# A change to a kernel

A Trainium2 kernel in raw Bass. Each change is traced through the code before it is run; then its result is given, and at the end why.

## The inputs

From the reference program:

~~~python
D_MODEL = 1024
BATCH = 1
SEQ = 256
DEPTH = 2
HEAD_DIM = 64
LRU_WIDTH = D_MODEL // 2
LRU_BLOCKS = LRU_WIDTH // HEAD_DIM
SB_HEADS = D_MODEL // 256
FOX_HEADS = D_MODEL // 256
SB_WIDTH = SB_HEADS * HEAD_DIM
FOX_WIDTH = FOX_HEADS * HEAD_DIM
D_MIX = LRU_WIDTH + SB_WIDTH + FOX_WIDTH
CONV_WIDTH = 4
LRU_C = 8.0
D_FF = 2816
Q_BLOCK = 128
N_SUB = 3
EPS = 1e-6
SPLIT_SIZES = (LRU_WIDTH, LRU_WIDTH,
               SB_WIDTH, SB_WIDTH, SB_WIDTH,
               FOX_WIDTH, FOX_WIDTH, FOX_WIDTH,
               FOX_HEADS)
N_IN = sum(SPLIT_SIZES)
SPLIT_POINTS = tuple(int(v) for v in np.cumsum(SPLIT_SIZES)[:-1])
CHUNK = 64
NEG_INF = -1e30
N_MIXERS = 4
GROUP_W = D_MODEL // N_MIXERS
D_MIX_2 = N_MIXERS * GROUP_W
POOL_WINDOWS = (2, 4, 8, 16)
N_POOL_GROUPS = len(POOL_WINDOWS)
POOL_GROUP = GROUP_W // N_POOL_GROUPS
CA_HEADS = GROUP_W // HEAD_DIM
CA_LEFT_CHUNKS = 8
CA_MAX_REL = 256
CA_REL_SIZE = CHUNK + CA_MAX_REL
SA_HEADS = GROUP_W // HEAD_DIM
def setup_inputs(seed=0):
    out = dict(first_inputs(seed))
    for name, value in second_inputs(seed + 1).items():
        if name != "x":
            out[name + "_2"] = value
    return out
def setup_inputs(seed=0):
    import zlib
    import numpy as np
    out = dict(_drawn_inputs(seed))
    spreads = {}
    factors = {'b_rgate': 8.0,
     'b_igate': 8.0,
     'g_mix_2': 3.311,
     'pool_scale_2': 4.66,
     'ca_rel_2': 2.877,
     'mla_g_cq_2': 8.0,
     'mla_g_ckv_2': 7.61,
     'g_group_2': 4.321,
     'g_ffn_2': 4.576}
    for name, (base, spread) in spreads.items():
        noise = np.random.default_rng([zlib.crc32(name.encode()), seed]).standard_normal(out[name].shape)
        drawn = base * np.exp(spread * noise) if base else spread * noise
        out[name] = jnp.asarray(drawn.astype(out[name].dtype))
    for name, factor in factors.items():
        out[name] = (out[name] * factor).astype(out[name].dtype)
    return out
~~~

## The kernel

This version passes the check below. Parts that the changes do not touch are left out, as marked.

~~~python
from contextlib import ExitStack
import numpy as np
import concourse.bass as bass
from concourse import mybir
F32 = mybir.dt.float32
F32R = mybir.dt.float32r
ALU = mybir.AluOpType
ACT = mybir.ActivationFunctionType
AX = mybir.AxisListType
D = 1024
S = 256
KD = 8
# ... lines 13 to 22 left out
LNEXP = "natural_log_exp_and_others"
def columns(spec):
    at, out = 0, {}
    for name, n in spec:
        out[name] = at
        at += n
    return out, at
CONST_SPEC = [("ident", 128), ("ones", 128), ("eps", 1), ("one", 1), ("bd", 128), ("ntri", 128), ("partner", 96), ("rev", 128), ("cos", 256), ("sin", 256),
              ("cnt", 512), ("causal", 128), ("nones", 128), ("chunk", 256), ("sbpos", 128), ("sb01", 128),
              ("onehot", 320)]
CONST, NCONST = columns(CONST_SPEC)
FIRST = CONST["bd"]
VEC_SPEC = [("c", 8), ("c2", 8), ("gfinal", 8), ("t5", 4)]
for _l in range(2):
    VEC_SPEC += [(f"bada{_l}", 72), (f"gnorm{_l}", 24), (f"convw{_l}", 16), (f"convb{_l}", 4), (f"br{_l}", 4),
                 (f"bi{_l}", 4), (f"lam{_l}", 4), (f"gmix{_l}", 8), (f"gqk{_l}", 2), (f"bf{_l}", 1),
                 (f"bmod{_l}", 48), (f"g2mix{_l}", 8), (f"gcq{_l}", 2), (f"gckv{_l}", 1),
                 (f"ggroup{_l}", 8), (f"gffn{_l}", 8), (f"wf{_l}", 32)]
VEC, NVEC = columns(VEC_SPEC)
SUBS = [("ffn", 0, 0), ("mix1", 0, 1), ("ffn", 0, 2), ("ffn", 1, 0), ("mix1", 1, 1), ("ffn", 1, 2),
        ("mix2", 0, 0), ("ffn", 0, 1), ("mix2", 1, 0), ("ffn", 1, 1)]
NSUB = len(SUBS)
NTICK = {"ffn": 33, "mix1": 14, "mix2": 14}
FIRST_ADA = 8
ADA_N = (21, 3, 20, 20, 3, 20, 3, 20, 2, 0)
NADA = 120
FFN_AT = {n: j for j, n in enumerate(n for n in range(NSUB) if SUBS[n][0] == "ffn")}
ATT0 = {1: 0, 4: 2, 6: 4, 8: 10}
# ... lines 51 to 60 stand in the diff
    if SUBS[n][0] == "ffn":
        at = [q for q in halves if q * NTICK["ffn"] // len(halves) == t]
    else:
        at = [q for q in halves if ADA_AT[SUBS[n][0]][q // 2] == t]
    return [(first + q // 2, q % 2) for q in at]
def build(nc, A):
    ctx = ExitStack()
    with ctx:
        def sb(name, shape, dtype=F32):
            return ctx.enter_context(nc.sbuf_tensor(name, shape, dtype))
        def sem(name):
            return ctx.enter_context(nc.semaphore(name))
        PS = ctx.enter_context(nc.psum_tensor("PS", [128, 8, 512], F32))
        ring = sb("ring", [128, NSLOT, SLOT])
        X = sb("X", [128, KD, S])
        HH = sb("HH", [128, KD, S], F32R)
        HL = sb("HL", [128, KD, S], F32R)
        WH = sb("WH", [128, NSPLIT, HALF], F32R)
        WL = sb("WL", [128, NSPLIT, HALF], F32R)
        WFH = sb("WFH", [128, 2, 32], F32R)
        WFL = sb("WFL", [128, 2, 32], F32R)
        SQ = sb("SQ", [128, KD, S])
        CN = sb("CN", [128, NCONST])
        VC = sb("VC", [128, NVEC])
        MOD = sb("MOD", [128, 240])
        AB = sb("AB", [128, 96])
        SM_ = sb("SMALL", [128, 160])
        R = sb("R", [128, S])
# ... lines 89 to 98 left out
        s_hi, s_lo, s_half = sem("s_hi"), sem("s_lo"), sem("s_half")
# ... lines 100 to 107 left out
        s_proj = sem("s_proj")
# ... lines 109 to 123 left out
        s_o, s_oss, s_od, s_ot, s_oh, s_ol = (sem("s_" + k) for k in ("o", "oss", "od", "ot", "oh", "ol"))
        s_op2, s_xp = sem("s_op2"), sem("s_xp")
# ... lines 126 to 140 left out
        for n, (kind, l, j) in enumerate(SUBS):
            UNIT0.append(len(units))
            if kind == "mix1":
                units += [(A[f"win{l}"][i], HALF) for i in range(8)] + [(A[f"winv{l}"][i], HALF) for i in range(2)]
                units += [(A[f"wout{l}"][i], HALF) for i in range(4)]
            elif kind == "mix2":
# ... lines 147 to 153 left out
        loads = [("ada", i) for i in range(FIRST_ADA)] + [("unit", 0)]
        for n in range(NSUB):
            for t in range(NTICK[SUBS[n][0]]):
                if UNIT0[n] + t + 1 < len(units):
                    loads.append(("unit", UNIT0[n] + t + 1))
                loads += [("ada", i) for i, j in ada_halves(n, t) if j == 0]
        place = {load: p for p, load in enumerate(loads)}
        def ada_source(i):
            return (f"ada{i // 36}", i % 36) if i < 72 else (f"mod{(i - 72) // 24}", (i - 72) % 24)
# ... lines 163 to 238 left out
        OT = [SQ[:, 4 + i, :] for i in range(4)]
        OUT = SCR[:, 0:2048].rearrange("p (t d) -> p t d", t=2)
        stat = [SM_[:, 32 + 16 * i:48 + 16 * i] for i in range(4)]
        spl = SM_[:, 96:112]
        ca = SM_[:, 0:16]
        def ca_of(j):
            return SM_[:, j:j + 1]
        cb = SM_[:, 16:32]
        def softmax_of(t):
            return v3(P_SM[t], 4)
        def softmax2_of(a, t):
            n = 128 * (t + 1)
            return P2_SM[a % 2][:, 0:4 * n].rearrange("p (h k) -> p h k", h=4)
        def score_bank(n, b, t):
            w = 128 * (t + 1)
            return PS[:, b:b + t + 1, :].rearrange("p a s -> p (a s)").rearrange("p (h k) -> p h k", h=4)
        def depth_of(n):
            return NF if SUBS[n][0] == "ffn" else KD
        def down_half(n):
            return 2 * UNIT0[n + 1] - KD * depth_of(n) // 8
        def ends_in(n, u):
            kt = depth_of(n)
            return [c for c in range(KD) if (kt * c + kt - 1) // 16 == u]
        def summed(n, c):
            last = depth_of(n) * (c + 1) - 1
            if last % 8 == 7:
                return s_half, down_half(n) + last // 8 + 1
            return s_op, 6 * FFN_AT[n] + c + 1 - (c > 3)
# ... lines 267 to 276 stand in the diff
            return f"gmix{SUBS[n][1]}" if SUBS[n][0] == "mix1" else f"ggroup{SUBS[n][1]}"
        block = ctx.enter_context(nc.Block())
        @block.sync
        def _(e):
            e.dma_start(VC[:, :], A["vecs"]).then_inc(s_vec, 16)
            e.dma_start(CN[:, 0:FIRST], A["consts"][:, 0:FIRST]).then_inc(s_const, 16)
            e.dma_start(x_rows, A["x"].rearrange("(t p) d -> p t d", p=128)).then_inc(s_xload, 16)
            for p, (kind, i) in enumerate(loads):
                if p >= NSLOT:
                    was, j = loads[p - NSLOT]
                    if was == "ada":
                        e.wait_ge(s_mod, j + 1)
                    else:
                        e.wait_ge(s_lo, 2 * j + 2)
                if kind == "ada":
                    name, j = ada_source(i)
                    e.dma_start(ring[:, p % NSLOT, :], A[name][j]).then_inc(s_slot[p % NSLOT], 16)
                else:
                    source, n = units[i]
                    e.dma_start(ring[:, p % NSLOT, 0:2 * n], source).then_inc(s_slot[p % NSLOT], 16)
                if p == 14:
                    e.dma_start(CN[:, FIRST:], A["consts"][:, FIRST:]).then_inc(s_const_rest, 16)
            for t in range(2):
                for g in range(2):
                    e.wait_ge(s_proj, 40 + 2 * t + g + 1)
                    e.dma_start(A["out"][128 * t:128 * t + 128, 512 * g:512 * g + 512],
                                OUT[:, t, 512 * g:512 * g + 512]).then_inc(s_out, 16)
            e.wait_ge(s_out, 64)
        @block.gpsimd
        def _(e):
# ... lines 307 to 317 left out
            for n, (kind, l, _) in enumerate(SUBS):
                if kind == "mix1":
                    e.wait_ge(s_hl, 8 * n + 1)
                    e.dma_start(SW1[:, :], A[f"gates{l}"]).then_inc(s_gates, 16)
                if kind == "mix2":
# ... lines 323 to 346 left out
        def _(e):
# ... lines 348 to 374 left out
            def columns(n, u, b, freed, between=None):
                if freed:
                    e.wait_ge(s_proj, PROJ0[n] + freed)
                cols(2 * UNIT0[n] + 2 * u, n, PS[:, b, 0:256], u == 0)
                if between:
                    between()
                cols(2 * UNIT0[n] + 2 * u + 1, n, PS[:, b, 256:512], False)
            def tokens(n, u, b, freed, between):
                e.wait_ge(s_proj, PROJ0[n] + freed)
                for i in range(2):
                    h = 2 * UNIT0[n] + 2 * u + i
                    wh, wl = (v3(w, 4) for w in half_of(h))
                    e.wait_ge(s_hi, h + 1)
                    for t in range(2):
                        out, q = PS[:, b, 256 * t:256 * t + 256], slice(128 * t, 128 * t + 128)
                        for k in range(4):
                            mm(out, HH[:, 4 * i + k, q], wh[:, k, :], start=i == 0 and t == 0 and k == 0, stop=False, skip=True)
                            mm(out, HL[:, 4 * i + k, q], wh[:, k, :], start=False, stop=False, skip=True)
                    e.wait_ge(s_lo, h + 1)
                    for t in range(2):
                        out, q = PS[:, b, 256 * t:256 * t + 256], slice(128 * t, 128 * t + 128)
                        for k in range(4):
                            last = mm(out, HH[:, 4 * i + k, q], wl[:, k, :], start=False, stop=i == 1 and k == 3, skip=True)
                    last.then_inc(s_half, 1)
                    if i == 0:
                        between()
            def turned_out(n, o):
                e.wait_ge(s_od, o + 1)
                if o > OUT0[n]:
                    e.wait_ge(s_ol, o)
                for c in range(2):
# ... lines 406 to 412 stand in the diff
                    if r == 0 and c >= 2:
                        e.wait_ge(s_xp, m8 + c - 1)
                    if r == 1 and c in (2, 3):
                        e.wait_ge(s_xp, m8 + c + 5)
                    if r == 1 and c >= 4:
                        e.wait_ge(s_x, 8 * n + c - 3)
                    for j, k in enumerate(ks):
                        i = len(ks) * c + j
                        h = hr + i // 8
                        wh, wl = (v3(w, KD) for w in half_of(h))
                        if i % 8 == 0:
                            e.wait_ge(s_hi, h + 1)
                        if c == 0 and SUBS[n][0] == "mix1" and k < 4:
                            e.wait_ge(s_gnl, 4 * SUBS[n][1] + k + 1)
                        elif c == 0:
                            e.wait_ge(s_ol, tile_ready(n, k))
                        mm(out, wh[:, i % 8, :], YH[:, k, :], start=j == 0, stop=False)
                        mm(out, wh[:, i % 8, :], YL[:, k, :], start=False, stop=False)
                        if i % 8 == 0:
                            e.wait_ge(s_lo, h + 1)
                        last = mm(out, wl[:, i % 8, :], YH[:, k, :], start=False, stop=j == len(ks) - 1)
                        if i % 8 == 7:
                            last.then_inc(s_half, 1)
                        elif j == len(ks) - 1:
                            last.then_inc(s_op2, 1)
                    for step in between.get(c, ()):
                        step()
            def out_proj(n, xh, xl, ready):
                kt = depth_of(n)
                h0 = down_half(n)
# ... lines 443 to 474 left out
            def mixer1(n):
                l = SUBS[n][1]
                a0, r0, p0, o0 = ATT0[n], TR0[n], PROJ0[n], OUT0[n]
# ... lines 478 to 494 left out
                def head_sums():
                    e.wait_ge(s_fxsq, l + 1)
                    e.wait_ge(s_fabs, l + 1)
                    for k in range(4):
                        last = mm(PS[:, 6 + k // 2, 256 * (k % 2):256 * (k % 2) + 256], bd, v3(FSQ, 4)[:, k, :])
                    last.then_inc(s_fxss, 1)
# ... lines 501 to 510 left out
                def fox_turn(t):
                    e.wait_ge(s_aex, a0 + t + 1)
                    for kt in range(t + 1):
                        r = t + kt
                        if r == 1:
                            e.wait_ge(s_gnr, l + 1)
                        if r == 2:
                            e.wait_ge(s_apt, r0 + 1)
                        for h in range(4):
                            last = e.transpose(PS[:, 6 + r % 2, 128 * h:128 * h + 128], softmax_of(t)[:, h, 128 * kt:128 * kt + 128], ident)
                        last.then_inc(s_atr, 1)
                def fox_values():
                    e.wait_ge(s_apt, r0 + 3)
                    e.wait_ge(s_proj, p0 + 9)
# ... lines 525 to 530 left out
                def stick_scores(p):
                    e.wait_ge(s_aex, a0 + p + 1)
                    for h in (2 * p, 2 * p + 1):
                        z = PS[:, 2 + h, 0:384]
                        mm(z[:, 0:256], SBK[:, h, 0:128], SBQ[:, p, :], start=True, stop=False, skip=True)
                        last = mm(z[:, 256:384], SBK[:, h, 128:256], SBQ[:, p, 128:256], start=False, stop=False, skip=True)
                    last.then_inc(s_z, 1)
# ... lines 538 to 541 left out
                        mm(c, ntri, s_, start=False, stop=False, skip=True)
                        mm(c[:, 128:256], nones, s_[:, 256:384], start=False, stop=False, skip=True)
                        last = mm(v3(c, 3)[:, 0:3:2, :], ident,
                                  const("sbpos").rearrange("p (o k) -> p o k", o=1).to_broadcast([128, 2, 128]),
                                  start=False, stop=True, skip=True)
                    last.then_inc(s_cum, 1)
                def stick_values(t):
                    e.wait_ge(s_ze, 2 * l + 2)
                    e.wait_ge(s_proj, p0 + 10)
                    for h in range(4):
                        for kt in range(t + 1):
                            q = 128 * (t + kt)
                            last = mm(PS[:, 2 + t, 64 * h:64 * h + 64], SBL[h // 2][:, h % 2, q:q + 128], SBV[:, kt, 64 * h:64 * h + 64],
                                      start=kt == 0, stop=kt == t)
                    last.then_inc(s_spv, 1)
                def recurrence_sums():
                    e.wait_ge(s_gnsq, l + 1)
                    for k in range(4):
                        last = mm(PS[:, 7, 0:256], ones, GT[:, k, :], start=k == 0, stop=k == 3)
                    last.then_inc(s_gnss, 1)
                def beside_sbv():
                    fox_turn(1)
                    stick_scores(1)
                    stick_sums(0)
                columns(n, 0, 0, 0)
                columns(n, 1, 1, 0)
                columns(n, 2, 0, 1, lambda: (gate(0), gate(1)))
                columns(n, 3, 1, 2, lambda: (gate(2), gate(3)))
# ... lines 570 to 576 stand in the diff
                e.wait_ge(s_fsel, 32)
# ... lines 578 to 597 stand in the diff
                    sum_square(n + 1, c)
            def bias_of_distance():
                mm(PS[0:4, 0, 0:320], VC[0:32, VEC["t5"]:VEC["t5"] + 4], const("onehot", None, 32)).then_inc(s_t5mm, 1)
            def mixer2(n):
                l = SUBS[n][1]
                h0 = 2 * UNIT0[n]
                a0, r0, p0, o0 = ATT0[n], TR0[n], PROJ0[n], OUT0[n]
                def latent(u, b, freed):
                    e.wait_ge(s_proj, p0 + freed)
                    out = PS[:, b, 0:256]
                    for i in range(2):
                        h = h0 + 2 * u + i
                        wh, wl = (v3(w, 4) for w in half_of(h))
                        e.wait_ge(s_hi, h + 1)
                        for k in range(4):
                            mm(out, wh[:, k, :], HH[:, 4 * i + k, :], start=i == 0 and k == 0, stop=False)
                            mm(out, wh[:, k, :], HL[:, 4 * i + k, :], start=False, stop=False)
                        e.wait_ge(s_lo, h + 1)
                        for k in range(4):
                            last = mm(out, wl[:, k, :], HH[:, 4 * i + k, :], start=False, stop=i == 1 and k == 3)
                        last.then_inc(s_half, 1)
                def index_scores(t, g):
                    m = 128 * (t + 1)
                    per = 512 // m
                    u = 6 * l + (g if t == 0 else 2 + g)
                    if u >= 6 * l + 2:
                        e.wait_ge(s_relu, u - 1)
                    for j in range(per):
# ... lines 626 to 708 left out
                def attend(a, t, r, o, of):
                    e.wait_ge(s_apt, r)
                    if o > o0:
                        e.wait_ge(s_o, o)
# ... lines 713 to 717 left out
                def pooled(t, o):
                    e.wait_ge(s_poolw, 32 * (l + 1))
                    e.wait_ge(s_pmix, l + 1)
                    e.wait_ge(s_o, o)
# ... lines 722 to 730 left out
                columns(n, 0, 0, 0)
                columns(n, 1, 1, 0)
                columns(n, 2, 0, 1)
                columns(n, 3, 1, 2)
                e.wait_ge(s_proj, p0 + 3)
# ... lines 736 to 742 left out
                e.wait_ge(s_proj, p0 + 4)
# ... lines 744 to 748 left out
                columns(n, 5, 1, 4, beside_saq)
                latent_sums()
                columns(n, 6, 0, 5, lambda: (keys(), values_of_latent()))
# ... lines 752 to 764 left out
                def beside_cak():
                    pooled(1, o0 + 3)
                    turn(a0 + 2, 0, r0 + 3)
                    turned_out(n, o0 + 1)
                    attend(a0 + 2, 0, r0 + 4, o0 + 4, of_sa)
                    turned_out(n, o0 + 2)
                    sa_score(a0 + 3, 1)
                columns(n, 7, 1, 6, beside_caq)
                attend(a0, 0, r0 + 1, o0, of_mla)
                tokens(n, 8, 0, 7, beside_cav)
                attend(a0 + 1, 1, r0 + 3, o0 + 2, of_mla)
                turned_out(n, o0)
                columns(n, 9, 1, 8, beside_cak)
                turned_out(n, o0 + 3)
                turn(a0 + 3, 1, r0 + 4)
                turned_out(n, o0 + 4)
                e.wait_ge(s_toe_ca, 64 * (l + 1))
                e.wait_ge(s_proj, p0 + 10)
# ... lines 783 to 787 left out
                turned_out(n, o0 + 5)
                out_round(n, 0, {
                    1: (lambda: turned_out(n, o0 + 6),),
                    2: (lambda: turn(a0 + 5, 1, r0 + 7),),
                    4: (lambda: attend(a0 + 5, 1, r0 + 9, o0 + 7, of_ca),),
                    6: (lambda: turned_out(n, o0 + 7),),
# ... lines 794 to 812 left out
            for n, (kind, l, _) in enumerate(SUBS):
                if n == 1:
                    e.wait_ge(s_const_rest, 16)
                if kind == "mix1":
                    mixer1(n)
                elif kind == "mix2":
# ... lines 819 to 832 left out
        def _(e):
# ... lines 834 to 840 left out
            def hi(u):
                if u >= len(units):
                    return
                w = units[u][1]
                e.wait_ge(*landed(("unit", u)))
                for i in (2 * u, 2 * u + 1):
                    if i >= NSPLIT:
                        e.wait_ge(s_half, i - NSPLIT + 1)
                    e.activation(half_of(i)[0], slot_of(("unit", u))[:, w * (i % 2):w * (i % 2) + w], ACT.Copy).then_inc(s_hi, 1)
# ... lines 850 to 861 left out
            def down(n):
                for u in range(NTICK[SUBS[n][0]])[-depth_of(n) // 2:]:
                    hi(UNIT0[n] + u + 1)
                    for c in ends_in(n, u - (NTICK[SUBS[n][0]] - depth_of(n) // 2)):
                        e.wait_ge(s_x, 8 * n + c + 1)
                        square(n + 1, c)
            def ffn(n):
                j = FFN_AT[n]
                for f in range(NF):
                    hi(UNIT0[n] + f + 1)
# ... lines 872 to 883 left out
            def tile_scale(n, o):
                ss, rs = SM_[:, 112 + o % 2:113 + o % 2], SM_[:, 114 + o % 2:115 + o % 2]
                e.wait_ge(s_o, o + 1)
# ... lines 887 to 889 left out
            def tile_out(n, o):
                at, t = OTILES[SUBS[n][0]][o - OUT0[n]]
# ... lines 892 to 896 left out
            def mixer1(n):
                l = SUBS[n][1]
                u0, h0 = UNIT0[n], 2 * UNIT0[n]
                a0, r0, p0, o0 = ATT0[n], TR0[n], PROJ0[n], OUT0[n]
                def projected(u, out, b, scale=1.0):
                    e.wait_ge(s_half, h0 + 2 * u + 2)
                    e.activation(out, pair(b), ACT.Copy, scale=scale).then_inc(s_proj, 1)
# ... lines 904 to 910 left out
                def stick_logs(p):
                    z, l_ = PS[:, 2 + 2 * p:4 + 2 * p, 0:384], SBL[p]
                    e.wait_ge(s_z, 2 * l + p + 1)
                    step(e.activation(l_, z, ACT.Abs))
                    step(e.activation(l_, l_, ACT.Exp, scale=-1.0))
                    e.activation(l_, l_, ACT.Ln, bias=one, scale=1.0).then_inc(s_zl, 1)
# ... lines 917 to 930 left out
                hi(u0 + 1)
                e.wait_ge(s_zero1, 4)
                projected(0, LX[:, 0:2, 3:259], 0)
                hi(u0 + 2)
                projected(1, LX[:, 2:4, 3:259], 1)
                hi(u0 + 3)
                gate_out(0)
                gate_out(1)
                projected(2, LG[:, 0:2, :], 0)
                hi(u0 + 4)
                gate_out(2)
                gate_out(3)
                projected(3, LG[:, 2:4, :], 1)
                e.wait_ge(s_proj, p0 + 4)
                e.activation(GT, LG, ACT.Square).then_inc(s_gelusq, 1)
                hi(u0 + 5)
                e.wait_ge(s_sig, 4 * l + 4)
                e.wait_ge(s_prep, 1)
                for i in range(4):
                    c = 8 * l + i
                    e.activation(TT[:, i, :], G[:, i, 0, :], ACT.Tanh, scale=spl[:, c:c + 1])
                e.wait_ge(s_gelup, l + 1)
                e.activation(GT, GT, ACT.Sigmoid, scale=2.0 * GELU_C).then_inc(s_lrut, 1)
                projected(4, FXR[:, 0:2, :], 0)
                hi(u0 + 6)
                lnexp()
                for i in range(4):
                    c = 8 * l + i
                    last = e.activation(AA[:, i, :], G[:, i, 0, :], ACT.Exp, scale=spl[:, c + 4:c + 5])
                last.then_inc(s_lrue, 1)
                e.wait_ge(s_fabs, l + 1)
                step(e.activation(F1, F1, ACT.Exp, scale=-1.0))
                e.activation(F1, F1, ACT.Ln, bias=one[0:4, :], scale=1.0).then_inc(s_fln, 1)
# ... lines 964 to 973 stand in the diff
                step(e.activation(sq, ms, ACT.Ln, bias=eps, scale=1.0 / 64))
                e.activation(sq, sq, ACT.Exp, scale=-0.5).then_inc(s_fxr, 1)
                projected(6, SBQ, 0, 0.125)
                hi(u0 + 8)
                e.wait_ge(s_ylru, l + 1)
                e.activation(GT, LG, ACT.Square).then_inc(s_gnsq, 1)
                e.wait_ge(s_half, h0 + 16)
                spread(SBK, 1).then_inc(s_proj, 1)
# ... lines 982 to 994 stand in the diff
                for k in range(4):
                    e.wait_ge(s_gny, 4 * l + k + 1)
                    e.activation(YH[:, k, :], LG[:, k, :], ACT.Copy).then_inc(s_gnh, 1)
                stick_weights(0)
# ... lines 999 to 1014 stand in the diff
                    square(n + 1, c)
            def mixer2(n):
                l = SUBS[n][1]
                u0, h0 = UNIT0[n], 2 * UNIT0[n]
                a0, r0, p0, o0 = ATT0[n], TR0[n], PROJ0[n], OUT0[n]
                def landed_in(u):
                    e.wait_ge(s_half, h0 + 2 * u + 2)
                def projected(u, out, b, scale=1.0):
                    landed_in(u)
                    e.activation(out, pair(b), ACT.Copy, scale=scale).then_inc(s_proj, 1)
                def by_head(dst, b):
                    src = pair(b)
                    e.activation(dst[0:64, 0:4:2, :], src[0:64, :, :], ACT.Copy)
                    return e.activation(dst[0:64, 1:4:2, :], src[64:128, :, :], ACT.Copy)
                def positive(t, g):
                    m = 128 * (t + 1)
                    per = 512 // m
                    u = 6 * l + (g if t == 0 else 2 + g)
                    e.wait_ge(s_tk, u + 1)
                    rl = RL[t][:, 0:8 * m].rearrange("p (h k) -> p h k", h=8)
                    e.activation(rl[:, g * per:(g + 1) * per, :], v3(PS[:, 4 + u % 2, :], per), ACT.Relu).then_inc(s_relu, 1)
                def exponents2(a, t, scale, turns):
                    p3, s3, st = softmax2_of(a, t), score_bank(n, 2, t), stat[a % 2]
                    at = 4 if a < a0 + 2 else 0
                    e.wait_ge(s_amx, a + 1)
                    e.wait_ge(s_atr, turns)
                    for h in range(4):
# ... lines 1042 to 1049 left out
                hi(u0 + 1)
                projected(0, IQ[:, 0:2, :], 0)
                hi(u0 + 2)
                projected(1, IQ[:, 2:4, :], 1)
                hi(u0 + 3)
# ... lines 1055 to 1060 left out
                e.activation(SAK[64:128, 1, :], PS[0:64, 0, 0:256], ACT.Copy).then_inc(s_proj, 1)
                hi(u0 + 4)
# ... lines 1063 to 1066 left out
                e.activation(MSQ[:, 0:2, :], pair(1), ACT.Square).then_inc(s_proj, 1)
# ... lines 1068 to 1072 left out
                hi(u0 + 5)
                landed_in(4)
                e.activation(MSQ[:, 2, :], PS[:, 0, 0:256], ACT.Square).then_inc(s_msq, 1)
                e.activation(CKV, PS[:, 0, 0:256], ACT.Copy).then_inc(s_proj, 1)
# ... lines 1077 to 1080 left out
                hi(u0 + 6)
# ... lines 1082 to 1089 left out
                hi(u0 + 7)
# ... lines 1091 to 1095 left out
                hi(u0 + 8)
# ... lines 1097 to 1100 left out
                hi(u0 + 9)
# ... lines 1102 to 1107 left out
                hi(u0 + 10)
# ... lines 1109 to 1120 left out
                e.activation(CAK[64:128, 1:4:2, :], src[64:128, :, :], ACT.Copy).then_inc(s_proj, 1)
                hi(u0 + 11)
# ... lines 1123 to 1132 left out
                hi(u0 + 12)
# ... lines 1134 to 1137 left out
                hi(u0 + 13)
                tile_out(n, o0 + 7)
                hi(u0 + 14)
# ... lines 1141 to 1154 left out
            hi(0)
            for n, (kind, l, _) in enumerate(SUBS):
# ... lines 1157 to 1164 left out
                if kind == "mix1":
                    mixer1(n)
                elif kind == "mix2":
# ... lines 1168 to 1171 left out
            for t in range(2):
                for g in range(2):
                    e.wait_ge(s_xt, 8 + 2 * t + g + 1)
                    e.activation(OUT[:, t, 512 * g:512 * g + 512], PS[:, 2 * t + g, :], ACT.Copy).then_inc(s_proj, 1)
        @block.vector
        def _(e):
# ... lines 1178 to 1189 left out
            def lo(u):
                if u >= len(units):
                    return
                w = units[u][1]
                taken.append(("unit", u))
                for i in (2 * u, 2 * u + 1):
                    wh, wl = half_of(i)
                    e.wait_ge(s_hi, i + 1)
                    tt(wl, slot_of(("unit", u))[:, w * (i % 2):w * (i % 2) + w], wh.bitcast(F32), ALU.subtract).then_inc(s_lo, 1)
            def ada_half(i, j):
                if j == 0:
                    taken.append(("ada", i))
                    e.wait_ge(*landed(("ada", i)))
                bias = vec(f"bada{i // 36}", 2 * (i % 36) + j) if i < 72 else vec(f"bmod{(i - 72) // 24}", 2 * ((i - 72) % 24) + j)
                w = slot_of(("ada", i))[:, D * j:D * j + D]
# ... lines 1205 to 1208 left out
            def ada(n, t):
                for i, j in ada_halves(n, t):
                    ada_half(i, j)
# ... lines 1212 to 1226 left out
            def gates(n):
                gcol = MOD[:, 24 * n + 16:24 * n + 24]
                e.wait_ge(s_mod, 12 * n + 12)
                if n < 6 and SUBS[n][0] == "ffn":
                    step(ts(gcol, gcol, 1.0, 0.5, ALU.add, ALU.mult))
                elif n < 6:
                    step(ts(gcol, gcol, 1.0, None, ALU.add, None))
# ... lines 1234 to 1238 left out
            def down(n):
                kind = SUBS[n][0]
                gates(n)
                first = NTICK[kind] - depth_of(n) // 2
                for t in range(first, NTICK[kind]):
                    lo(UNIT0[n] + t + 1)
                    for c in ends_in(n, t - first):
                        residual(n, c)
                    ada(n, t)
            def ffn(n):
                j = FFN_AT[n]
                for f in range(NF):
                    lo(UNIT0[n] + f + 1)
# ... lines 1252 to 1255 left out
                    ada(n, f)
# ... lines 1257 to 1290 left out
            def tile_rest(n, o):
                at, t = OTILES[SUBS[n][0]][o - OUT0[n]]
                q = slice(128 * t, 128 * t + 128)
                e.wait_ge(s_oh, o + 1)
                for c in range(2):
                    last = stt(YL[:, at + c, q], PS[:, 7, 256 + 128 * c:384 + 128 * c], vec(gains_of(n), at + c),
                               YH[:, at + c, q].bitcast(F32), ALU.mult, ALU.subtract)
                last.then_inc(s_ol, 1)
            def partial(n, c):
                e.wait_ge(*summed2(n, 0, c))
                stt(X[:, c, :], out_bank2(0, c), MOD[:, 24 * n + 16 + c:24 * n + 17 + c], X[:, c, :], ALU.mult,
                    ALU.add).then_inc(s_xp, 1)
            def mixer1(n):
                l = SUBS[n][1]
                u0 = UNIT0[n]
                a0, r0, p0, o0 = ATT0[n], TR0[n], PROJ0[n], OUT0[n]
                cw, cbv = VEC[f"convw{l}"], VEC[f"convb{l}"]
                F0, F1 = FT[0:4, 0, :], FT[0:4, 1, :]
                def conv(i):
                    e.wait_ge(s_proj, p0 + i // 2 + 1)
# ... lines 1311 to 1327 left out
                def fox_tile(t):
# ... lines 1329 to 1332 left out
                    tt(v3(OT[t], 4), v3(PS[:, 6 + t, 0:256], 4),
                       st[:, 12:16].rearrange("p (h o) -> p h o", o=1).to_broadcast([128, 4, 64]), ALU.mult).then_inc(s_o, 1)
                def stick_tile(t):
                    e.wait_ge(s_spv, 2 * l + t + 1)
                    e.tensor_copy(OT[2 + t], PS[:, 2 + t, 0:256]).then_inc(s_o, 1)
                def stick_softplus(p):
                    s_ = SBS[p]
                    e.wait_ge(s_zl, 2 * l + p + 1)
                    step(stt(s_, PS[:, 2 + 2 * p:4 + 2 * p, 0:384], 0.0, SBL[p], ALU.max, ALU.add))
                    for h in range(2):
                        diag = v3(s_[:, h, :], 3)[:, 0:3:2, :]
                        last = tt(diag, diag, const("sb01").rearrange("p (o k) -> p o k", o=1).to_broadcast([128, 2, 128]), ALU.mult)
                    last.then_inc(s_zs, 1)
                lo(u0 + 1)
                ada(n, 0)
                lo(u0 + 2)
                conv(0)
                conv(1)
                lo(u0 + 3)
                conv(2)
                conv(3)
                lo(u0 + 4)
                ada(n, 3)
                e.wait_ge(s_gelusq, l + 1)
                step(ts(GT, GT, 0.044715, 1.0, ALU.mult, ALU.add))
                tt(GT, GT, LG, ALU.mult).then_inc(s_gelup, 1)
                lo(u0 + 5)
                e.wait_ge(s_sig, 4 * l + 4)
                tt(U, U, G[:, :, 1, :], ALU.mult)
                e.wait_ge(s_wf, l + 1)
                step(ts(F0, PS[0:4, 6, 0:256], VC[0:4, VEC[f"bf{l}"]:VEC[f"bf{l}"] + 1], None, ALU.add, None))
                stt(F1, F0, -1.0, F0, ALU.mult, ALU.max).then_inc(s_fabs, 1)
# ... lines 1365 to 1371 stand in the diff
                stt(TT, q, 1.0, TT, ALU.add, ALU.mult).then_inc(s_om, 1)
                e.wait_ge(s_fln, l + 1)
                step(stt(F0, F0, 0.0, F1, ALU.min, ALU.subtract))
                step(e.tensor_tensor_scan(F1, F0, F0, 0.0, ALU.add, ALU.bypass))
                e.wait_ge(s_zero1, 4)
                every = F1.rearrange("p (o s) -> p o s", o=1).to_broadcast([4, 4, 256])
                ts(FK[64:68, :, :], every, -1.0, None, ALU.mult, None)
                ts(FQ[96:100, :, :], every, 1.0, None, ALU.mult, None).then_inc(s_F, 1)
                e.wait_ge(s_mult, l + 1)
                step(tt(TT, TT, U, ALU.mult))
                for i in range(3):
                    e.tensor_tensor_scan(U[:, i, :], AA[:, i, :], TT[:, i, :], 0.0, ALU.mult, ALU.add)
                step(e.tensor_tensor_scan(U[:, 3, :], AA[:, 3, :], TT[:, 3, :], 0.0, ALU.mult, ALU.add))
                lo(u0 + 7)
                tt(LG, U, GT, ALU.mult).then_inc(s_ylru, 1)
                head_norms()
                lo(u0 + 8)
                maxima(0)
                maxima(1)
                lo(u0 + 9)
                e.wait_ge(s_gnr, l + 1)
# ... lines 1393 to 1398 stand in the diff
                    e.wait_ge(s_gnh, 4 * l + k + 1)
                    tt(YL[:, k, :], LG[:, k, :], YH[:, k, :].bitcast(F32), ALU.subtract).then_inc(s_gnl, 1)
                fox_tile(0)
                fox_tile(1)
                lo(u0 + 11)
                diagonal(n, o0)
# ... lines 1405 to 1425 stand in the diff
                    e.wait_ge(*summed2(n, 1, c))
                    stt(X[:, c, :], out_bank2(1, c), MOD[:, 24 * n + 16 + c:24 * n + 17 + c], X[:, c, :], ALU.mult,
                        ALU.add).then_inc(s_x, 1)
            def mixer2(n):
                l = SUBS[n][1]
                u0 = UNIT0[n]
                a0, r0, p0, o0 = ATT0[n], TR0[n], PROJ0[n], OUT0[n]
                rq = SM_[:, 118:120]
                def index_sum(t):
                    m = 128 * (t + 1)
                    rl = RL[t][:, 0:8 * m].rearrange("p (h k) -> p h k", h=8)
                    sc = SC[t][:, 0:m]
                    e.wait_ge(s_sav, l + 1)
                    for h in range(8):
                        e.wait_ge(s_relu, 6 * l + (h // 4 + 1 if t == 0 else 3 + h // 2))
                        ins = stt(sc, rl[:, h, :], IW[:, t, h:h + 1], chunk_of[t] if h == 0 else sc, ALU.mult, ALU.add)
                        if h < 7:
                            step(ins)
                    ins.then_inc(s_wsum, 1)
                def largest(t, rounds):
                    m = 128 * (t + 1)
                    m8 = stat[2 + t][:, 0:8]
                    for r in rounds:
                        src = SC[t][:, 0:m] if r == 0 else WK[t][:, 0:m]
                        if r == 0:
                            e.wait_ge(s_wsum, 2 * l + t + 1)
                        step(e.max(m8, src))
                        step(e.match_replace(WK[t][:, 0:m], m8, src, LOWEST))
# ... lines 1454 to 1458 left out
                def key_turn():
                    cos, sin = const("cos"), const("sin")
                    k1, k2 = ROT[64:96, 0:256], ROT[64:96, 256:512]
                    e.wait_ge(s_proj, p0 + 3)
# ... lines 1463 to 1492 left out
                def attended2(a, o):
# ... lines 1494 to 1498 left out
                    tt(v3(OT[o % 4], 4), v3(PS[:, 6, 0:256], 4),
                       st[:, 12:16].rearrange("p (h o) -> p h o", o=1).to_broadcast([128, 4, 64]), ALU.mult).then_inc(s_o, 1)
                def pooled(t, o):
                    e.wait_ge(s_poolmm, 2 * l + t + 1)
                    tile_free(o)
                    tt(OT[o % 4], PS[:, 6, 0:256], PSR, ALU.mult).then_inc(s_o, 1)
                def pool_sums(part):
                    cnt = v3(const("cnt"), 2)
                    if part == 0:
                        e.wait_ge(s_zero2, 9)
                        e.wait_ge(s_proj, p0 + 7)
# ... lines 1510 to 1523 left out
                lo(u0 + 1)
                ada(n, 0)
                lo(u0 + 2)
                ada(n, 1)
                lo(u0 + 3)
                ada(n, 2)
                lo(u0 + 4)
# ... lines 1531 to 1533 left out
                lo(u0 + 5)
# ... lines 1535 to 1537 left out
                lo(u0 + 6)
                latent_norm()
                largest(0, (3, 4, 5))
                lo(u0 + 7)
# ... lines 1542 to 1544 left out
                lo(u0 + 8)
# ... lines 1546 to 1551 left out
                lo(u0 + 9)
# ... lines 1553 to 1558 left out
                tile_rest(n, o0)
# ... lines 1560 to 1563 left out
                lo(u0 + 10)
                tile_rest(n, o0 + 1)
                diagonal(n, o0 + 3)
                attended2(a0 + 2, o0 + 4)
                tile_rest(n, o0 + 2)
                diagonal(n, o0 + 4)
                maxima2(a0 + 3, 1)
                tile_rest(n, o0 + 3)
                lo(u0 + 11)
                tile_rest(n, o0 + 4)
# ... lines 1574 to 1578 left out
                tile_rest(n, o0 + 5)
                diagonal(n, o0 + 6)
                gates(n)
                partial(n, 0)
                lo(u0 + 12)
                partial(n, 1)
                tile_rest(n, o0 + 6)
                partial(n, 2)
                partial(n, 3)
                attended2(a0 + 5, o0 + 7)
                partial(n, 4)
                diagonal(n, o0 + 7)
                partial(n, 5)
                lo(u0 + 13)
                partial(n, 6)
                tile_rest(n, o0 + 7)
                partial(n, 7)
                lo(u0 + 14)
                e.wait_ge(s_xp, 8 * MIX_AT[n] + 8)
# ... lines 1598 to 1613 left out
            lo(0)
            for n, (kind, l, _) in enumerate(SUBS):
# ... lines 1616 to 1618 left out
                if kind == "mix1":
                    mixer1(n)
                elif kind == "mix2":
# ... lines 1622 to 1671 left out
def lay_out(a):
# ... lines 1673 to 1691 left out
    for l in range(2):
# ... lines 1693 to 1709 left out
        out[f"ada{l}"] = turned(a["w_ada"][l])
# ... lines 1711 to 1722 left out
        out[f"wout{l}"] = np.concatenate([blocks(wo[list(ks)].reshape(-1, 1024)) for ks in ROUNDS["mix1"]])
# ... lines 1724 to 1728 left out
        out[f"gates{l}"] = np.ascontiguousarray(g.transpose(2, 0, 1, 3)).reshape(128, 1024)
# ... lines 1730 to 1755 left out
        out[f"wout2_{l}"] = np.concatenate([blocks(w[list(ks)].reshape(-1, 1024)) for ks in ROUNDS["mix2"]])
# ... lines 1757 to 1782 left out
~~~

## The check

Each version is built for the chip and then run in the instruction-level simulator with its race detector on. The run must end, and the outputs must be finite and agree with the reference within bounds. A version can fail by a data race, a semaphore race, a deadlock, NaN or inf, wrong values, a read of memory that it has not written, or a refusal by the build. The simulator fills memory that was never written with NaN and refuses most reads of bytes that still belong to an earlier tile.

## Change 1, to the kernel above

~~~diff
--- before.py
+++ after.py
@@ -51,10 +51,10 @@
 TR0 = {1: 0, 4: 3, 6: 6, 8: 15}
 MIX_AT = {1: 0, 4: 1, 6: 2, 8: 3}
 PROJ0 = {1: 0, 4: 10, 6: 20, 8: 30}
-ROUNDS = {"mix1": ((0, 1, 2, 3, 6, 7), (4, 5)), "mix2": ((6, 7, 0, 1, 4, 5), (2, 3))}
+ROUNDS = {"mix1": ((0, 1, 2, 3), (6, 7, 4, 5)), "mix2": ((6, 7, 0, 1, 4, 5), (2, 3))}
 OTILES = {"mix1": ((6, 0), (6, 1), (4, 0), (4, 1)), "mix2": ((6, 0), (0, 0), (6, 1), (0, 1), (4, 0), (4, 1), (2, 0), (2, 1))}
 OUT0 = {1: 0, 4: 4, 6: 8, 8: 16}
-ADA_AT = {"mix1": (0, 3, 5), "mix2": (0, 1, 2)}
+ADA_AT = {"mix1": (0, 3, 8), "mix2": (0, 1, 2)}
 def ada_halves(n, t):
     first = FIRST_ADA + sum(ADA_N[:n])
     halves = range(2 * ADA_N[n])
@@ -267,10 +267,13 @@
         def tile_ready(n, k):
             return OUT0[n] + max(i for i, (at, _) in enumerate(OTILES[SUBS[n][0]]) if at == k - k % 2) + 1
         def summed2(n, r, c):
-            last = (6 * c + 5, 49 + 2 * c)[r]
+            k, k0 = (len(ROUNDS[SUBS[n][0]][i]) for i in (r, 0))
+            last = (k0 * KD if r else 0) + k * c + k - 1
             if last % 8 == 7:
                 return s_half, down_half(n) + last // 8 + 1
-            return s_op2, 12 * MIX_AT[n] + 6 * r + c + 1 - (c > 3)
+            if SUBS[n][0] == "mix1":
+                return s_op2, 8 * SUBS[n][1] + 4 * r + c // 2 + 1
+            return s_op2, 16 + 12 * SUBS[n][1] + 6 * r + c + 1 - (c > 3)
         def out_bank2(r, c):
             return PS[:, ((0, 1), (2, 3, 0, 1))[r][c % (2, 4)[r]], 0:256]
         def gains_of(n):
@@ -406,7 +409,7 @@
                     last = mm(PS[:, 7, 256 + 128 * c:384 + 128 * c], OT[o % 4][:, 128 * c:128 * c + 128], DG[o % 2])
                 last.then_inc(s_ot, 1)
             def out_round(n, r, between):
-                ks, hr = ROUNDS[SUBS[n][0]][r], down_half(n) + 6 * r
+                ks, hr = ROUNDS[SUBS[n][0]][r], down_half(n) + r * len(ROUNDS[SUBS[n][0]][0])
                 m8 = 8 * MIX_AT[n]
                 for c in range(KD):
                     out = out_bank2(r, c)
@@ -570,7 +573,8 @@
                 forget()
                 columns(n, 4, 0, 3)
                 columns(n, 5, 1, 4)
-                columns(n, 6, 0, 5, head_sums)
+                columns(n, 6, 0, 5)
+                head_sums()
                 columns(n, 7, 1, 6)
                 e.wait_ge(s_fox, l + 1)
                 e.wait_ge(s_F, l + 1)
@@ -578,20 +582,19 @@
                 e.wait_ge(s_sig, 4 * l + 4)
                 fox_score(0)
                 fox_score(1)
-                e.wait_ge(s_proj, p0 + 7)
-                tokens(n, 8, 0, 7, lambda: (recurrence_sums(), fox_turn(0)))
-                e.wait_ge(s_proj, p0 + 8)
-                stick_scores(0)
+                def beside_fxv():
+                    e.wait_ge(s_proj, p0 + 8)
+                    stick_scores(0)
+                    recurrence_sums()
+                    fox_turn(0)
+                tokens(n, 8, 0, 7, beside_fxv)
                 tokens(n, 9, 1, 8, beside_sbv)
                 fox_values()
                 stick_sums(1)
-                turned_out(n, o0)
-                turned_out(n, o0 + 1)
-                stick_values(0)
-                stick_values(1)
                 out_round(n, 0, {
-                    1: (lambda: turned_out(n, o0 + 2),),
-                    2: (lambda: turned_out(n, o0 + 3),),
+                    1: (lambda: turned_out(n, o0), lambda: turned_out(n, o0 + 1)),
+                    2: (lambda: stick_values(0), lambda: stick_values(1)),
+                    5: (lambda: turned_out(n, o0 + 2), lambda: turned_out(n, o0 + 3)),
                 })
                 out_round(n, 1, {c: (lambda c=c: sum_square(n + 1, c - 3),) for c in range(3, KD)})
                 for c in range(KD - 3, KD):
@@ -964,10 +967,10 @@
                 e.wait_ge(s_om, l + 1)
                 e.activation(TT, TT, ACT.Sqrt).then_inc(s_mult, 1)
                 projected(5, FXR[:, 2:4, :], 1)
-                hi(u0 + 7)
                 sq = v3(FSQ, 4)
                 e.wait_ge(s_proj, p0 + 6)
                 e.activation(sq, FXR, ACT.Square).then_inc(s_fxsq, 1)
+                hi(u0 + 7)
                 lnexp()
                 e.wait_ge(s_fxss, l + 1)
                 ms = v3(PS[:, 6:8, :].rearrange("p a s -> p (a s)"), 4)
@@ -982,13 +985,13 @@
                 hi(u0 + 9)
                 exponents(0)
                 exponents(1)
+                stick_logs(0)
                 e.wait_ge(s_gnss, l + 1)
                 step(e.activation(GT[:, 0, :], PS[:, 7, 0:256], ACT.Ln, bias=eps, scale=1.0 / 512))
                 e.activation(GT[:, 0, :], GT[:, 0, :], ACT.Exp, scale=-0.5).then_inc(s_gnr, 1)
                 by_keys(0)
                 projected(8, FXV, 0)
                 hi(u0 + 10)
-                stick_logs(0)
                 by_keys(1)
                 by_keys(2)
                 stick_logs(1)
@@ -999,16 +1002,16 @@
                 projected(9, SBV, 1)
                 tile_scale(n, o0)
                 tile_scale(n, o0 + 1)
+                hi(u0 + 11)
                 stick_weights(1)
-                hi(u0 + 11)
                 tile_out(n, o0)
                 tile_out(n, o0 + 1)
+                hi(u0 + 12)
                 tile_scale(n, o0 + 2)
                 tile_scale(n, o0 + 3)
+                hi(u0 + 13)
                 tile_out(n, o0 + 2)
-                hi(u0 + 12)
                 tile_out(n, o0 + 3)
-                hi(u0 + 13)
                 hi(u0 + 14)
                 for c in range(KD):
                     e.wait_ge(s_x, 8 * n + c + 1)
@@ -1365,7 +1368,6 @@
                 e.wait_ge(s_lrut, l + 1)
                 tt(GT, GT, LG, ALU.mult)
                 lo(u0 + 6)
-                ada(n, 5)
                 q = G[:, :, 0, :]
                 e.wait_ge(s_lrue, l + 1)
                 step(tt(q, AA, AA, ALU.mult))
@@ -1393,6 +1395,7 @@
                 for k in range(4):
                     stt(LG[:, k, :], LG[:, k, :], vec(f"gmix{l}", k), GT[:, 0, :], ALU.mult, ALU.mult).then_inc(s_gny, 1)
                 stick_softplus(0)
+                ada(n, 8)
                 lo(u0 + 10)
                 stick_softplus(1)
                 for k in range(4):
@@ -1405,21 +1408,23 @@
                 diagonal(n, o0 + 1)
                 tile_rest(n, o0)
                 tile_rest(n, o0 + 1)
+                gates(n)
+                partial(n, 0)
+                partial(n, 1)
+                lo(u0 + 12)
+                partial(n, 2)
                 stick_tile(0)
                 stick_tile(1)
-                gates(n)
+                partial(n, 3)
                 diagonal(n, o0 + 2)
+                partial(n, 4)
                 diagonal(n, o0 + 3)
-                partial(n, 0)
-                lo(u0 + 12)
-                tile_rest(n, o0 + 2)
-                partial(n, 1)
-                tile_rest(n, o0 + 3)
-                for c in range(2, 6):
-                    partial(n, c)
+                partial(n, 5)
                 lo(u0 + 13)
                 partial(n, 6)
+                tile_rest(n, o0 + 2)
                 partial(n, 7)
+                tile_rest(n, o0 + 3)
                 lo(u0 + 14)
                 e.wait_ge(s_xp, 8 * MIX_AT[n] + 8)
                 for c in range(KD):
~~~

### Trace

1. The hunks, in order.
 - `ROUNDS["mix1"]` becomes (0,1,2,3) then (6,7,4,5); `ADA_AT["mix1"]` moves its last tick from 5 to 8.
 - `summed2` gets general counts over `s_half` and `s_op2`; `out_round` gets a general `hr`.
 - Tensor queue: `head_sums` goes after `columns(n, 6, ...)`. `stick_scores(0)` moves inside `tokens(n, 8, ...)`. The turns of tiles o0 and o0+1 go after c=1 of round 0, `stick_values` after c=2, and the turns of o0+2 and o0+3 after c=5 (banks 7, 2, 3).
 - Scalar queue: `s_fxsq` comes before `hi(u0 + 7)`, `stick_logs(0)` before the wait on `s_gnss`, and `hi(u0+11..13)` are re-placed.
 - Vector queue: `ada(n, 5)` becomes `ada(n, 8)`; `partial`, `stick_tile`, `diagonal` and `tile_rest` are reordered.

2. Weight halves. For mix1, `down_half(n)` is 2*UNIT0[n+1] - 8. Round 0 has i = 4c+j, running 0..31, so h covers hr..hr+3. Round 1 starts at `down_half(n) + 4` and covers four more, eight in all. `wout` is laid out by iterating over `ROUNDS["mix1"]`, so the blocks follow the new order. mix2 has len 6, so its start stays at +6. This closes.

3. The `s_op2` counts. In mix1 round 0 the last index is 4c+3: 3, 7, 11, 15, ..., 31. Odd c ends on 7 mod 8 and increments `s_half`; even c increments `s_op2`. That is four per round and eight per mixer, so `8*l + 4*r + c//2 + 1` is exact: c=0 gives 1, c=6 gives 4, round 1 c=0 gives 5. The two mix1 mixers (n=1, 4) precede the mix2 ones, so mix2 starts at 16. In mix2, 6c+5 hits 7 mod 8 at c=3 and c=7, and 49+2c also hits it at c=3 and c=7, so there are six per round. The formula with `- (c > 3)` agrees.

4. Ada placement. `ada_halves(n, 8)` is now non-empty for mix1 and `ada(n, 8)` is called once, between `stick_softplus(0)` and `lo(u0 + 10)`. The `loads` list is built from the same function at t=8, after unit UNIT0+9, which matches vector order: `lo(u0 + 9)`, ada, `lo(u0 + 10)`. Does `gates(n)` get its `s_mod` in time? All of this mixer's halves precede it on the same queue. Closed.

5. `head_sums`. Its two waits, `s_fxsq` and `s_fabs`, now come after all of unit 6. On the scalar side the square comes before `hi(u0 + 7)`. From the scalar queue, unit 6 needs only `hi(u0 + 6)` and proj p0+5, both earlier. `hi(u0 + 7)` waits for `s_half`, which unit 6's matmuls can raise without `head_sums`. NSPLIT is left out; two buffers would suffice here. No cycle.

6. `stick_scores(0)` inside `tokens(n, 8, ...)`. It waits for proj p0+8, given by `spread(SBK, 1)` before `hi(u0 + 9)`, and for `s_aex` a0+1, from `exponents(0)`. `stick_logs(0)` then waits for `s_z` 2l+1. None of these needs the scalar work behind `stick_logs(0)`. `recurrence_sums` follows and feeds `s_gnss`. Whether `SBL[0]` shares bytes with something live earlier is in left-out lines.

7. Bank 2 in round 1. `out_bank2(1, 0)` is bank 2, which `stick_tile(0)` reads. The first matmul of round 1 uses k=6 and waits only for `s_ol` o0+2. Does anything order it after `stick_tile`? The tensor queue has already passed `turned_out(n, o0 + 2)` and `turned_out(n, o0 + 3)`, whose `s_od` waits need diagonals issued after waits on scalar work for tiles written by `stick_tile`. The ordering would hold if that point is reached.

8. First turns, n=1, o0=0. The tensor queue finishes c=0 and c=1, then runs `turned_out(n, 0)`, which waits for `s_od` 1. It then runs `turned_out(n, 1)`, which waits for `s_od` 2 and `s_ol` 1. The vector queue runs `diagonal(o0)`, `diagonal(o0+1)`, `tile_rest(o0)`, `tile_rest(o0+1)` before any `partial`, so none of these waits on later tensor columns. c=2 waits for `s_xp` m8+1, from `partial(n, 0)`, which has its sum. Then come `stick_values(0)` and `stick_values(1)`. Fine.

9. Middle columns. c=3, 4 and 5 wait for `s_xp` 2, 3 and 4 (`c - 1`). The vector queue runs partial 0, 1, `lo(u0 + 12)`, partial 2, both stick tiles, partial 3. Stick tiles need `s_spv`, issued after c=2. partial 3 needs column 3. So `s_xp` 4 arrives and column 5 can run.

10. The turns after c=5. `for step in between.get(c, ()): step()` runs after column c's matmuls and before column c+1, on the one tensor queue.
 - `turned_out(n, o0 + 2)` waits for `s_od` 3 and `s_ol` 2. The diagonal follows partial 3, and `s_ol` 2 exists from `tile_rest(o0+1)`.
 - `turned_out(n, o0 + 3)` runs `if o > OUT0[n]: e.wait_ge(s_ol, o)`, so it waits for `s_ol` 3.
 - Only `tile_rest` and its `last.then_inc(s_ol, 1)` raise that count here; the third increment is `tile_rest(n, o0 + 2)`.

 Where is that on the vector queue? The order is `partial(n, 5)`, `lo(u0 + 13)`, `partial(n, 6)`, `tile_rest(n, o0 + 2)`. `partial(n, 6)` waits on `summed2(n, 0, 6)`: last = 27, 27 % 8 = 3, so `s_op2` must reach 0+0+3+1 = 4. Increments come at c = 0, 2, 4, 6; after c=5 the count is 3, and the fourth belongs to column 6.

11. Could the wait be met otherwise? Column 6 stands behind `turned_out(n, o0 + 3)` on the tensor queue. The Trainium skill (TensorE page) says matmuls start and complete in program order, and that the reorder window only pulls weight loads ahead. On the vector side the skill describes a strict FIFO, so `tile_rest(n, o0 + 2)` cannot pass `partial(n, 6)`. The cycle is:
 - tensor waits for `s_ol` 3;
 - vector waits for `s_op2` 4;
 - each increment lies behind the other's wait.

 In the earlier version the fourth turn was after c=2, while `tile_rest(o0+2)` stood after `partial(n, 0)` only, so that schedule had no such edge.

12. Remaining places. `hi(u0 + 12)` and `hi(u0 + 13)` now precede `tile_scale(o0+2)` and `tile_out(o0+2)`; whether their `s_half` waits are met depends on NSPLIT, which is left out. They could stop the same region earlier, but with the same kind of failure.

13. Weighing. The counts in `summed2`, the halves and the ada order hold. The cycle of step 10 uses printed lines only and arises in the first mix1 sublayer on every schedule. The hidden aliasing of `SBL[0]` is merely possible. The forecast is a hang at `turned_out(n, o0 + 3)` for n=1.

Verdict before the run: it deadlocks (chance of passing: 3 in 100).

### Result

The version failed with a data race.

~~~text
PsumBankConflict: PSUM bank conflict (core 0): PE WRITE(PS) and the earlier Activation READ(PS) both use PSUM bank 1, partitions 0-31, and nothing orders them: the earlier instruction is Activation instruction #241 and engine PE is only synchronized with Activation instructions through #239.
Prior Instruction I-16062 : ACT Activation wait:S[s_half]>=86 out=[dt.float32@SCR_set+8704:[[22284, 128], [1, 512]]] in=[dt.float32@PS_set+512:[[4096, 128], [1, 512]], 0, 1, 0] func=ActivationFunctionType.Copy  update:S[s_proj]++1
Current Instruction I-3381 :  PE Matmult out=[dt.float32@PS_set+512:[[4096, 128], [1, 256]]] in=[dt.float32r@YH_51_set:[[2048, 128], [1, 256]], dt.float32r@WH_set+2560:[[4096, 128], [1, 128]]] start_tensor_calc=True stop_tensor_calc=False tile_size=(128, 128) tile_position=(0, 0) 
~~~

## Trying a fix

The PE matmul writes bank 1; the earlier read is Activation's `projected(9, SBV, 1)`, whose `s_half` wait of 86 is 66+18+2 for n=1. Offset 2560 in WH fits `out_round` round 0, c=1. `fox_values` waits for `s_proj` only up to p0+9. The count p0+10 was waited for in `stick_values`, which the change moved behind c=2; it must precede column 1, and before the round is the plain place. Step 10 found a further fault: the fourth turn after c=5 needs `s_ol` o0+3, behind `partial(n, 6)`. Moving it to c=6 would fail: WH rows of 4096 hold likely four halves, so `hi(u0 + 13)`, before `tile_out(n, o0 + 2)`, needs `s_half` h0+24, given by column 7. The turn must follow c=7.

~~~diff
--- before.py
+++ after.py
@@ -592,8 +592,10 @@
                 fox_values()
                 stick_sums(1)
+                e.wait_ge(s_proj, p0 + 10)
                 out_round(n, 0, {
                     1: (lambda: turned_out(n, o0), lambda: turned_out(n, o0 + 1)),
                     2: (lambda: stick_values(0), lambda: stick_values(1)),
-                    5: (lambda: turned_out(n, o0 + 2), lambda: turned_out(n, o0 + 3)),
+                    5: (lambda: turned_out(n, o0 + 2),),
+                    7: (lambda: turned_out(n, o0 + 3),),
                 })
                 out_round(n, 1, {c: (lambda c=c: sum_square(n + 1, c - 3),) for c in range(3, KD)})
~~~

The new wait orders the read of bank 1 before column 1, and `projected(9, SBV, 1)` needs nothing from round 0. After c=7 both `s_op2` 4 and `s_half` h0+24 exist, so `partial(n, 6)`, `tile_out(n, o0 + 2)` and `tile_rest(n, o0 + 2)` can run before the fourth turn. Round 1 reaches column 3 on `s_xp` alone, which frees `hi(u0 + 14)`. Waits or aliases in left-out lines remain the risk; passing is likely. Chance of passing: 83 in 100.

The patched version passed the check.

The run confirms that the patched version, not run on a chip, passes; neither of its two edits was tested alone. It cures the race. The wait also holds column 0, which writes bank 0; a step after column 0 would do. The fourth turn loses its place before columns 6 and 7. "on `s_xp` alone" is false: column 0 of round 1 also waits for `s_ol` up to o0+4, `s_hi` and `s_lo`.

## Why change 1 failed

The rule is that a TensorE write needs an order after the last ScalarE read of the same PSUM bank. The Trainium skill's PSUM page asks for guarding by bank and quadrant. Before the change, `stick_values(0)` ran ahead of the round, and its `e.wait_ge(s_proj, p0 + 10)` protected bank 1. Column 0's `s_gnl` and `s_hi` waits reach only ScalarE work that stands before the copy, and column 1 has no `s_xp` or `s_hi` wait.

A chip would be exposed too: by the same page, a TensorE write beside a ScalarE read in one bank and quadrant raises `PSUM_COLLISION` and gives wrong reads. The matmul could also overwrite values not yet copied.

The trace in hindsight. Step 8 went wrong. It walked "c=0 and c=1" through `s_od`, `s_ol` and `s_xp`, called the order "Fine", and never asked who last read banks 0 and 1. Step 1 had already listed only "banks 7, 2, 3" for the moved tensor work. The trace never mentions the wait inside the moved `stick_values`, `e.wait_ge(s_proj, p0 + 10)`. Setting `out_bank2` beside `projected(9, SBV, 1)` would have shown the gap.

Step 7 says that the first matmul of round 1 "waits only for `s_ol` o0+2"; it also waits for `s_hi`, since its `i` is 0.

The cycle of steps 10 and 11 is in the code, but it lies behind column 1, so the race is met first, and no run showed the hang. Step 11 misplaces the vector queue's stop. A half holds `KD` blocks of 128 and the message gives `WH` rows of 4096, so there are four halves. The second half of `hi(u0 + 13)` therefore needs `s_half` h0+24, from column 7, and the vector queue would stop in `lo(u0 + 13)`, ahead of `partial(n, 6)`. The patched version lacks both cycles: the fourth turn follows column 7, when `hi(u0 + 13)` has its halves free and `partial(n, 6)` has its sum. Step 13 forecast the hang as the failure, although the race stands earlier on the tensor queue.

To carry over. When a change moves a block that contains a wait past other instructions on the same queue, list every bank or buffer those instructions reuse and find what still orders each reuse after the last access on another engine that it must follow.
